# A change to a kernel

A Trainium2 kernel in Tile for eight cores. Each change is traced through the code before it is run; then its result is given, and at the end why.

## The inputs

From the reference program:

~~~python
D_MODEL = 4096
BATCH = 1
SEQ = 256
DEPTH = 1
GRID_W = 64
CTX_LEN = 256
HEAD_DIM = 128
D_ATT = D_MODEL // 2
N_Q_HEADS = D_ATT // HEAD_DIM
N_KV_HEADS = N_Q_HEADS // 4
Q_PER_KV = N_Q_HEADS // N_KV_HEADS
D_KV = N_KV_HEADS * HEAD_DIM
D_LRU = D_MODEL // 2
LRU_BLOCKS = 16
LRU_BLOCK_DIM = D_LRU // LRU_BLOCKS
CONV_WIDTH = 4
CONV_PAD = (2, 1)
LRU_C = 8.0
ROPE_THETA = 10000.0
Q_BLOCK = 128
D_MIX = D_ATT + D_LRU
D_IN = D_ATT + 2 * D_KV + D_ATT + D_LRU + D_LRU
SPLITS = (D_ATT, D_ATT + D_KV, D_ATT + 2 * D_KV, 2 * D_ATT + 2 * D_KV, 2 * D_ATT + 2 * D_KV + D_LRU)
EPS = 1e-6
kernel_name = "hymba_rglru_gqa_dit_layer"
_drawn_inputs = setup_float32
def setup_float32(seed: int = 0) -> dict:
    key = jax.random.key(0)
    ks = jax.random.split(key, 20)
    f32 = jnp.float32
    nrm = lambda k, shape, s: jax.random.normal(k, shape, f32) * s
    a0 = jax.random.uniform(ks[16], (DEPTH, 2, D_LRU), f32, 0.9, 0.999)
    a_base = a0 ** (1.0 / LRU_C)
    lam = jnp.log(a_base) - jnp.log1p(-a_base)
    return {
        "x": nrm(ks[0], (BATCH, SEQ, D_MODEL), 1.0),
        "c": nrm(ks[1], (BATCH, D_MODEL), 1.0),
        "ctx": nrm(ks[2], (BATCH, CTX_LEN, D_MODEL), 1.0),
        "c_ctx": nrm(ks[3], (D_MODEL,), 1.0),
        "w_ada": nrm(ks[4], (DEPTH, D_MODEL, 3 * D_MODEL), D_MODEL ** -0.5),
        "b_ada": nrm(ks[5], (DEPTH, 3 * D_MODEL), 0.01),
        "norm_w": 1.0 + nrm(ks[6], (DEPTH, D_MODEL), 0.01),
        "w_in": nrm(ks[7], (DEPTH, D_MODEL, D_IN), D_MODEL ** -0.5),
        "q_norm_w": 1.0 + nrm(ks[8], (DEPTH, HEAD_DIM), 0.01),
        "k_norm_w": 1.0 + nrm(ks[9], (DEPTH, HEAD_DIM), 0.01),
        "conv_w": nrm(ks[10], (DEPTH, CONV_WIDTH, D_LRU), CONV_WIDTH ** -0.5),
        "conv_b": nrm(ks[11], (DEPTH, D_LRU), 0.01),
        "lru_wa": nrm(ks[12], (DEPTH, 2, LRU_BLOCKS, LRU_BLOCK_DIM, LRU_BLOCK_DIM), LRU_BLOCK_DIM ** -0.5),
        "lru_ba": nrm(ks[13], (DEPTH, 2, D_LRU), 0.01),
        "lru_wx": nrm(ks[14], (DEPTH, 2, LRU_BLOCKS, LRU_BLOCK_DIM, LRU_BLOCK_DIM), LRU_BLOCK_DIM ** -0.5),
        "lru_bx": nrm(ks[15], (DEPTH, 2, D_LRU), 0.01),
        "lru_lambda": lam,
        "out_norm_att": 1.0 + nrm(ks[17], (DEPTH, D_ATT), 0.01),
        "out_norm_lru": 1.0 + nrm(ks[18], (DEPTH, D_LRU), 0.01),
        "w_out": nrm(ks[19], (DEPTH, D_MIX, D_MODEL), D_MIX ** -0.5),
    }
def setup_float32(seed=0):
    import zlib
    import numpy as np
    out = dict(_drawn_inputs(seed))
    spreads = {}
    factors = {'b_ada': 4.221,
     'norm_w': 8.0,
     'q_norm_w': 8.0,
     'k_norm_w': 8.0,
     'conv_b': 8.0,
     'lru_ba': 64.0,
     'lru_bx': 64.0,
     'out_norm_att': 63.911,
     'out_norm_lru': 63.83}
    for name, (base, spread) in spreads.items():
        noise = np.random.default_rng([zlib.crc32(name.encode()), seed]).standard_normal(out[name].shape)
        drawn = base * np.exp(spread * noise) if base else spread * noise
        out[name] = __import__('jax').numpy.asarray(drawn.astype(out[name].dtype))
    for name, factor in factors.items():
        out[name] = (out[name] * factor).astype(out[name].dtype)
    return out
def setup_inputs():
    return {k: jnp.asarray(v).astype(jnp.bfloat16) for k, v in setup_float32(0).items()}
~~~

## The kernel

This version passes the check below.

~~~python
import numpy as np
import ml_dtypes
import concourse.bass as bass
from concourse import mybir
from concourse.libnrt import PhysicalAddress, TRN2_NUM_CORES_PER_NODE
from concourse.kernels.custom_comms.operand import DstId, remote_transfer
from concourse.kernels.custom_comms.subchip_allgather import plan
BF = mybir.dt.bfloat16
F32 = mybir.dt.float32
ALU = mybir.AluOpType
ACT = mybir.ActivationFunctionType
AX = mybir.AxisListType
GROUP = [list(range(8))]
MESH = ("core_a", "core_b", "hbm")
def input_shard_spec():
    return {
        "x": (None, None, MESH),
        "ctx": (None, None, MESH),
        "norm_w": (None, MESH),
        "conv_w": (None, None, MESH),
        "conv_b": (None, MESH),
        "lru_wa": (None, None, MESH, None, None),
        "lru_wx": (None, None, MESH, None, None),
        "lru_ba": (None, None, MESH),
        "lru_bx": (None, None, MESH),
        "lru_lambda": (None, None, MESH),
        "out_norm_att": (None, MESH),
        "out_norm_lru": (None, MESH),
        "w_out": (None, None, MESH),
    }
def rope_consts():
    d = np.arange(128)
    f = 10000.0 ** (-(d % 32) / 32.0)
    tok = np.arange(256)
    pos = np.where(d[:, None] < 64, (tok // 64)[None, :], (tok % 64)[None, :])
    ang = pos * f[:, None]
    cs = np.concatenate([np.cos(ang), np.sin(ang)], axis=1).astype(np.float32)
    rot = np.zeros((128, 128), np.float32)
    for m in range(128):
        if (m % 64) < 32:
            rot[m + 32, m] = -1.0
        else:
            rot[m - 32, m] = 1.0
    return cs, rot
def kernel(tc, ins, outs):
    nc = tc.nc
    cs_np, rot_np = rope_consts()
    ident_d = nc.inline_tensor(np.eye(128).astype(ml_dtypes.bfloat16), name="ident_d")
    cs_d = nc.inline_tensor(cs_np, name="cs_d")
    rot_d = nc.inline_tensor(rot_np.astype(ml_dtypes.bfloat16), name="rot_d")
    NOSYNC = mybir.DependencyInfo(mybir.DependencyClass.NoSync, mybir.DependencyReason.DATA)
    SYNC = mybir.DependencyInfo(mybir.DependencyClass.Sync, mybir.DependencyReason.DATA)
    w_in, w_ada, w_out = ins["w_in"][0], ins["w_ada"][0], ins["w_out"][0]
    b_ada = ins["b_ada"][0]
    with tc.sbuf_pool(name="sb", bufs=1) as sb, tc.psum_pool(name="ps", bufs=1) as ps, \
            tc.manual_schedule(engines={mybir.EngineType.PE, mybir.EngineType.SP, mybir.EngineType.Activation, mybir.EngineType.DVE}):
        loads = []
        pid = nc.sync.partition_id()
        xs = sb.tile([128, 4, 512], BF, name="xs")
        for s, key in enumerate(("x", "ctx")):
            nc.scalar.dma_start(out=xs[:, 2 * s:2 * s + 2, :], in_=ins[key][0].rearrange("(t p) d -> p t d", p=128))
        crow = sb.tile([64, 128], BF, name="crow")
        nc.scalar.dma_start(out=crow[0:32, :], in_=ins["c"][0].rearrange("(r p) -> r p", p=128))
        nc.scalar.dma_start(out=crow[32:64, :], in_=ins["c_ctx"].rearrange("(r p) -> r p", p=128))
        apid = nc.scalar.partition_id()
        def big(out, in_, depth=3):
            i = nc.sync.dma_start(out=out, in_=in_)
            if len(loads) >= depth:
                tc.add_manual_dep(i.ins, loads[-depth].ins.name, SYNC, reason="throttle")
            loads.append(i)
            return i
        def after(later, earlier, info=NOSYNC):
            tc.add_manual_dep(later.ins, earlier.ins.name, info, reason="order")
        wada_t, win_t, wo = {}, {}, {}
        def load_wada(h, q, kind):
            t = sb.tile([128, 8, 256], BF, name="wada", tag="w4", bufs=18)
            big(t[:], w_ada[q * 1024:(q + 1) * 1024, :].rearrange("(k p) c -> p k c", p=128)
                [:, :, bass.ds(pid * 512 + kind * 4096 + h * 256, 256)])
            wada_t[h, q, kind] = t
        COLS = {"kv": (2048, 128), "q": (0, 256), "xl": (5120, 256), "ga": (3072, 256), "gl": (7168, 256)}
        kv_off = 2048 + (pid % 2) * 512 + (pid // 2) * 128
        w_in_v = w_in.rearrange("(r m p) c -> m p r c", m=4, p=128)
        def load_win(h, names, js=(0, 1)):
            for n in names:
                for j in js:
                    off, wd = COLS[n]
                    t = sb.tile([128, 8, wd], BF, name=f"win_{n}{h}{j}", tag="wkv" if wd == 128 else "w4",
                                bufs=4 if wd == 128 else 18)
                    win_t[n, h, j] = t
                    big(t[:], w_in_v[2 * h + j][:, :, bass.ds(kv_off if n == "kv" else pid * wd + off, wd)])
        def load_wo(c, i):
            t = sb.tile([128, 8, 256], BF, name="wo", tag="w4", bufs=18)
            big(t[:], w_out[i * 1024:(i + 1) * 1024, :].rearrange("(k p) c -> p k c", p=128)[:, :, c * 256:(c + 1) * 256])
            wo[c, i] = t
        for q in range(2):
            for kind in range(2):
                load_wada(0, q, kind)
        ident = sb.tile([128, 128], BF, name="ident")
        nc.scalar.dma_start(out=ident[:], in_=ident_d[:])
        prm = sb.tile([48, 128], BF, name="prm")
        R_SH, R_SC, R_GT, R_NW, R_QN, R_KN, R_CW, R_CB = 0, 4, 8, 12, 16, 17, 18, 26
        R_BA, R_BX, R_LM, R_NA, R_NL, N_PRM = 28, 32, 36, 40, 42, 44
        nc.scalar.dma_start(
            out=prm[R_SH:R_SH + 12, :],
            in_=b_ada.rearrange("(m y) -> m y", m=3)[:, bass.ds(apid * 512, 512)].rearrange("m (r p) -> m r p", p=128))
        nc.scalar.dma_start(out=prm[R_NW:R_NW + 4, :], in_=ins["norm_w"][0].rearrange("(r p) -> r p", p=128))
        for row, key in ((R_QN, "q_norm_w"), (R_KN, "k_norm_w")):
            nc.gpsimd.dma_start(out=prm[row:row + 1, :], in_=ins[key][:, :])
        nc.gpsimd.dma_start(out=prm[R_CW:R_CW + 8, :], in_=ins["conv_w"][0].rearrange("k (b p) -> (k b) p", p=128))
        nc.gpsimd.dma_start(out=prm[R_CB:R_CB + 2, :], in_=ins["conv_b"][0].rearrange("(b p) -> b p", p=128))
        for row, key in ((R_BA, "lru_ba"), (R_BX, "lru_bx"), (R_LM, "lru_lambda")):
            nc.gpsimd.dma_start(out=prm[row:row + 4, :], in_=ins[key][0].rearrange("d (b p) -> (d b) p", p=128))
        for row, key in ((R_NA, "out_norm_att"), (R_NL, "out_norm_lru")):
            nc.gpsimd.dma_start(out=prm[row:row + 2, :], in_=ins[key][0].rearrange("(b p) -> b p", p=128))
        ones = sb.tile([128, 128], BF, name="ones")
        nc.vector.memset(ones[:], 1.0)
        pw = sb.tile([128, 4], F32, name="pw")
        nc.vector.memset(pw[:], -0.5)
        for q in range(2, 4):
            for kind in range(2):
                load_wada(0, q, kind)
        def gather(dst, src, stream):
            with tc.collective(replica_groups=GROUP, shared_outs=[dst], sems=1, stream=stream) as cc:
                (recv,) = cc.sems
                cc.remote_dma_broadcast_einops(dst, src, remote_sem=recv, repeat="R p f -> S p R f")
                cc.wait_inc(recv, 16, acquire=[dst])
        def pair_gather(dst, src, stream):
            with tc.collective(replica_groups=GROUP, shared_outs=[dst[:]], sems=2, stream=stream) as cc:
                arrived, passed = cc.sems
                told = cc.remote_sem_update_broadcast(passed).ins
                n = TRN2_NUM_CORES_PER_NODE if plan(2, 0) == plan(2, 1) else 4 * TRN2_NUM_CORES_PER_NODE
                for arm in tc.SwitchCoreId([mybir.EngineType.Pool], n=n):
                    me = plan(2, arm.node_id_4 & 1)[arm.pa.phys]
                    sends = []
                    for w in me.writes:
                        pa = PhysicalAddress.from_phys(w.dst)
                        sends.append(remote_transfer(
                            dst_ids=[DstId(rid=pa.rid, pnc=pa.pnc)], dma_engine_mask=w.engines,
                            remote_sem=arrived.sem, src=src, dst=dst[:, me.rank]))
                    cc.remote_dma_fused(sends)
                cc.wait_inc(arrived, 16, acquire=[dst[:]])
                cc.wait_inc(passed, told.remote_sem_inc(), acquire=[dst[:]])
        def rsqrt(out, in_, scale, eps, n, nm):
            m = sb.tile([128, n], F32, name="ms_" + nm)
            nc.vector.tensor_scalar(out=m[:], in0=in_, scalar1=scale, scalar2=eps, op0=ALU.mult, op1=ALU.add)
            nc.gpsimd.tensor_tensor(out=out, in0=m[:], in1=pw[:, 0:n], op=ALU.pow)
        def diag(out, col, n, nm):
            hi = sb.tile([128, n], BF, name="dhi_" + nm)
            lo = sb.tile([128, n], F32, name="dlo_" + nm)
            split(hi[:], lo[:], col)
            for i in range(n):
                nc.vector.tensor_scalar(out=out[:, i, 0], in0=ident[:], scalar1=col[:, i:i + 1], scalar2=None, op0=ALU.mult)
                nc.vector.tensor_scalar(out=out[:, i, 1], in0=ident[:], scalar1=lo[:, i:i + 1], scalar2=None, op0=ALU.mult)
        def spread(out, d, n):
            for i in range(n):
                for e in range(2):
                    nc.tensor.matmul(out[:, i * 128:(i + 1) * 128], lhsT=ones[:], rhs=d[:, i, e], start=e == 0, stop=e == 1)
        def split(hi, lo, src):
            nc.vector.tensor_copy(out=hi, in_=src)
            nc.vector.tensor_tensor(out=lo, in0=src, in1=hi, op=ALU.subtract)
        ssq = sb.tile([128, 4], F32, name="ssq")
        junk = sb.tile([128, 512], F32, name="junk", tag="dk")
        junk2 = sb.tile([128, 512], F32, name="junk2", tag="kn")
        for t in range(4):
            if t % 2 == 0:
                nc.scalar.activation(out=junk[:], in_=xs[:, t], func=ACT.Square, accum_out=ssq[:, t:t + 1])
            else:
                nc.vector.scalar_tensor_tensor(out=junk2[:], in0=xs[:, t], scalar=1.0, in1=xs[:, t], op0=ALU.mult,
                                               op1=ALU.mult, accum_out=ssq[:, t:t + 1])
        ssq_all = sb.tile([128, 8, 4], F32, name="ssq_all")
        gather(ssq_all[:], ssq[:], "ssq")
        pt = ps.tile([128, 64], BF, name="pt", tag="m", bufs=2)
        nc.tensor.transpose(pt[:], crow[:], ident[0:64, 0:64])
        cT = sb.tile([128, 64], F32, name="cT")
        nc.vector.tensor_copy(out=cT[:], in_=pt[:])
        cth = sb.tile([128, 64], F32, name="cth")
        nc.scalar.activation(out=cth[:], in_=cT[:], func=ACT.Tanh, scale=0.5)
        nc.vector.scalar_tensor_tensor(out=cth[:], in0=cth[:], scalar=1.0, in1=cT[:], op0=ALU.add, op1=ALU.mult)
        sc = sb.tile([128, 32, 4], BF, name="sc")
        cv = cth[:].rearrange("p (s k) -> p s k", s=2)
        sch = sc[:, :, 0:2].rearrange("p k s -> p s k")
        nc.vector.tensor_scalar(out=sch, in0=cv, scalar1=0.5, scalar2=None, op0=ALU.mult)
        nc.vector.scalar_tensor_tensor(out=sc[:, :, 2:4].rearrange("p k s -> p s k"), in0=cv, scalar=0.5, in1=sch,
                                       op0=ALU.mult, op1=ALU.subtract)
        ssum = sb.tile([128, 4], F32, name="ssum")
        nc.vector.reduce_sum(out=ssum[:], in_=ssq_all[:].rearrange("p r t -> p t r"), axis=AX.X)
        rs = sb.tile([128, 4], F32, name="rs")
        rsqrt(rs[:], ssum[:], 1.0 / 4096, 1e-6, 4, "x")
        rhi = sb.tile([128, 4], BF, name="rhi")
        rlo = sb.tile([128, 4], F32, name="rlo")
        split(rhi[:], rlo[:], rs[:])
        drs = sb.tile([128, 4, 2, 128], BF, name="drs")
        for t in range(4):
            nc.vector.tensor_scalar(out=drs[:, t, 0], in0=ident[:], scalar1=rs[:, t:t + 1], scalar2=None, op0=ALU.mult)
            nc.vector.tensor_scalar(out=drs[:, t, 1], in0=ident[:], scalar1=rlo[:, t:t + 1], scalar2=None, op0=ALU.mult)
        xT = sb.tile([128, 4, 512], F32, name="xT", tag="x8")
        def transpose_x(js):
            for j in js:
                px = ps.tile([128, 512], F32, name="px", tag=("ga", "gl")[j % 2])
                for t in range(4):
                    for e in range(2):
                        nc.tensor.matmul(px[:, t * 128:(t + 1) * 128], lhsT=xs[:, t, j * 128:(j + 1) * 128],
                                         rhs=drs[:, t, e], start=t == 0 and e == 0, stop=e == 1, skip_group_check=True)
                nc.scalar.copy(out=xT[:, j], in_=px[:])
        pr = sb.tile([128, 48], F32, name="pr")
        spn = sb.tile([128, 4], F32, name="spn")
        bg = sb.tile([128, 8], F32, name="bg")
        nh = sb.tile([128, 4], F32, name="nh")
        cwd = sb.tile([128, 8, 128], BF, name="cwd")
        def params():
            pt2 = ps.tile([128, 48], BF, name="pt2", tag="m", bufs=2)
            nc.tensor.transpose(pt2[:, 0:N_PRM], prm[0:N_PRM, :], ident[0:N_PRM, 0:N_PRM])
            nc.vector.tensor_copy(out=pr[:, 0:N_PRM], in_=pt2[:, 0:N_PRM])
        def derived_params():
            lam = pr[:, R_LM:R_LM + 4]
            sp1 = sb.tile([128, 4], F32, name="sp1")
            nc.scalar.activation(out=sp1[:], in_=lam, func=ACT.Abs)
            nc.scalar.activation(out=sp1[:], in_=sp1[:], func=ACT.Exp, scale=-1.0)
            nc.scalar.activation(out=sp1[:], in_=sp1[:], func=ACT.Ln, bias=1.0)
            sp4 = sb.tile([128, 4], F32, name="sp4")
            nc.vector.tensor_scalar(out=sp4[:], in0=lam, scalar1=-1.0, scalar2=0.0, op0=ALU.mult, op1=ALU.max)
            nc.vector.tensor_tensor(out=spn[:], in0=sp1[:], in1=sp4[:], op=ALU.add)
            nc.vector.tensor_scalar(out=spn[:], in0=spn[:], scalar1=-4.0, scalar2=None, op0=ALU.mult)
            nc.vector.tensor_scalar(out=bg[:], in0=pr[:, R_BA:R_BA + 8], scalar1=0.5, scalar2=None, op0=ALU.mult)
            nc.vector.tensor_scalar(out=nh[:], in0=pr[:, R_NA:R_NA + 4], scalar1=0.5, scalar2=None, op0=ALU.mult)
            for i in range(8):
                cw = nc.gpsimd.tensor_scalar(out=cwd[:, i], in0=ident[:], scalar1=pr[:, R_CW + i:R_CW + i + 1], scalar2=1.0,
                                        op0=ALU.mult, op1=ALU.mult)
                after(cw, hs_last[0, "act"], SYNC)
        hT, hs_last = {}, {}
        def modulate(h, hooks={}):
            pm = ps.tile([128, 2, 2, 4], F32, name="pm", tag="m", bufs=2)
            first = True
            for q in range(4):
                for kind in range(2):
                    wt = wada_t[h, q, kind]
                    for k in range(8):
                        for jj in range(2):
                            nc.tensor.matmul(pm[:, kind, jj, :], lhsT=wt[:, k, jj * 128:(jj + 1) * 128],
                                             rhs=sc[:, q * 8 + k, :], start=first, stop=(q == 3 and k == 7),
                                             skip_group_check=True)
                            first = False
                if q in hooks:
                    hooks[q]()
            mb = sb.tile([128, 2, 2, 2], F32, name=f"mb{h}")
            for kind in range(2):
                nc.vector.tensor_tensor(
                    out=mb[:, kind], in0=pm[:, kind, :, 0:2],
                    in1=pr[:, 4 * kind + 2 * h:4 * kind + 2 * h + 2].unsqueeze(2).to_broadcast([128, 2, 2]), op=ALU.add)
            nc.vector.tensor_tensor(out=mb[:], in0=mb[:], in1=pm[:, :, :, 2:4], op=ALU.add)
            ma = sb.tile([128, 2, 2], F32, name=f"ma{h}")
            nc.vector.scalar_tensor_tensor(
                out=ma[:], in0=mb[:, 1], scalar=1.0,
                in1=pr[:, R_NW + 2 * h:R_NW + 2 * h + 2].unsqueeze(2).to_broadcast([128, 2, 2]),
                op0=ALU.add, op1=ALU.mult)
            for jj in range(2):
                hs = sb.tile([128, 512], BF, name=f"hs{h}{jj}", tag=f"hs{jj}")
                nc.vector.tensor_scalar(out=hs[:, 0:256], in0=xT[:, 2 * h + jj, 0:256], scalar1=ma[:, jj, 0:1],
                                        scalar2=mb[:, 0, jj, 0:1], op0=ALU.mult, op1=ALU.add)
                hs_last[h, "act"] = hs_last[h, jj] = nc.scalar.activation(out=hs[:, 256:512], in_=xT[:, 2 * h + jj, 256:512], func=ACT.Identity,
                                                         scale=ma[:, jj, 1:2], bias=mb[:, 0, jj, 1:2])
                hT[h, jj] = sb.tile([128, 8, 516], BF, name=f"hT{h}{jj}", tag=f"hT{h}{jj}")[:, :, 0:512]
                gather(hT[h, jj], hs[:], f"h{h}{jj}")
        acc = {}
        def project(h, names, jj, rs=range(8)):
            for r in rs:
                st, sp = h == 0 and jj == 0 and r == 0, h == 1 and jj == 1 and r == 7
                mv = hT[h, jj][:, r, :]
                for n in names:
                    wt = win_t[n[:2] if n[:2] == "xl" else n, h, jj]
                    if n == "kv":
                        nc.tensor.matmul(acc[n][:], lhsT=wt[:, r, :], rhs=mv, start=st, stop=sp, skip_group_check=True)
                    elif n in ("xl0", "xl1"):
                        b = int(n[2])
                        nc.tensor.matmul(acc[n][:], lhsT=wt[:, r, b * 128:(b + 1) * 128], rhs=mv,
                                         start=st, stop=sp, skip_group_check=True)
                    else:
                        for b in range(2):
                            nc.tensor.matmul(acc[n][:, b * 256:(b + 1) * 256], lhsT=wt[:, r, b * 128:(b + 1) * 128],
                                             rhs=mv[:, 0:256], start=st and b == 0, stop=sp, skip_group_check=True)
        L = ("ga", "gl")
        modulate(0, {1: params, 2: lambda: transpose_x((0, 1))})
        load_win(0, ("xl",), (0,))
        load_win(0, ("kv",), (0,))
        load_win(0, ("xl",), (1,))
        load_win(0, ("kv",), (1,))
        load_win(0, ("q", "ga"))
        transpose_x((2, 3))
        derived_params()
        for q in range(4):
            for kind in range(2):
                load_wada(1, q, kind)
        acc.update({n: ps.tile([128, 512], F32, name="a_" + n, tag=n) for n in ("xl0", "xl1", "kv", "q", "ga", "gl")})
        warm = ps.tile([128, 512], F32, name="warm", tag="m", bufs=2)
        for _ in range(8):
            nc.tensor.matmul(warm[:], lhsT=ident[:], rhs=xs[:, 0, :], start=True, stop=True)
        for j in range(2):
            project(0, ("xl0", "xl1"), j)
            project(0, ("kv",), j)
        for n in ("q", "ga"):
            for j in range(2):
                project(0, (n,), j)
        load_win(0, ("gl",))
        modulate(1)
        project(0, ("gl",), 0)
        project(0, ("gl",), 1)
        load_win(1, ("kv",), (0,))
        load_win(1, ("xl",), (0,))
        after(loads[-1], hs_last[1, 0], SYNC)
        load_win(1, ("kv", "xl"), (1,))
        load_win(1, ("q",), (0,))
        project(1, ("kv",), 0)
        project(1, ("xl0",), 0)
        project(1, ("xl1",), 0)
        project(1, ("kv",), 1)
        kvs = sb.tile([128, 512], F32, name="kvs", tag="la3")
        kvs_w = nc.scalar.copy(out=kvs[:], in_=acc["kv"][:])
        kv2 = sb.tile([128, 2, 512], F32, name="kv2", tag="x8")
        pair_gather(kv2, kvs[:], "kv")
        load_win(1, ("q",), (1,))
        after(loads[-1], kvs_w, SYNC)
        cs = sb.tile([128, 2, 256], F32, name="cs")
        nc.sync.dma_start(out=cs[:].rearrange("p a t -> p (a t)"), in_=cs_d[:])
        rot = sb.tile([128, 128], BF, name="rot")
        nc.sync.dma_start(out=rot[:], in_=rot_d[:])
        lw = sb.tile([128, 2, 4, 128], BF, name="lw")
        nc.sync.dma_start(out=lw[:, 0], in_=ins["lru_wa"][0].rearrange("d b i j -> i (d b) j"))
        nc.sync.dma_start(out=lw[:, 1], in_=ins["lru_wx"][0].rearrange("d b i j -> i (d b) j"))
        xp = sb.tile([128, 2, 2, 260], BF, name="xp")
        nc.gpsimd.memset(xp[:], 0.0)
        u = sb.tile([128, 2, 768], BF, name="u")
        qtr = sb.tile([128, 1], F32, name="qtr")
        nc.vector.memset(qtr[:], 0.25)
        za, zx, la, lg, asqr, lm = {}, {}, {}, {}, {}, {}
        def lru_pad(b):
            (nc.scalar.copy if b else nc.vector.tensor_copy)(out=xp[:, b, :, 2:258], in_=acc[f"xl{b}"][:].rearrange("p (s t) -> p s t", s=2))
        def lru_conv(b):
            pc = ps.tile([128, 2, 256], F32, name="pc", tag="m", bufs=2)
            for k in range(4):
                nc.tensor.matmul(pc[:], lhsT=cwd[:, k * 2 + b], rhs=xp[:, b, :, k:k + 256], start=k == 0, stop=k == 3)
            return pc
        def lru_u(b, pc):
            nc.scalar.activation(out=u[:, b, 256:768], in_=pc[:].rearrange("p s t -> p (s t)"), func=ACT.Identity,
                                 bias=pr[:, R_CB + b:R_CB + b + 1])
        def lru_wrap(b):
            nc.gpsimd.tensor_copy(out=u[:, b, 0:256], in_=u[:, b, 512:768])
        def lru_src(i):
            b, d = i % 2, i // 2
            return u[:, b, 0:512] if d == 0 else u[:, b, 256:768]
        def lru_gates(i, tags):
            za[i] = ps.tile([128, 512], F32, name="za", tag=tags[0])
            nc.tensor.matmul(za[i][:], lhsT=lw[:, 0, i], rhs=lru_src(i), start=True, stop=True)
            zx[i] = ps.tile([128, 512], F32, name="zx", tag=tags[1])
            nc.tensor.matmul(zx[i][:], lhsT=lw[:, 1, i], rhs=lru_src(i), start=True, stop=True)
        def lru_act(i, between=lambda: None):
            la[i] = sb.tile([128, 512], F32, name=f"la{i}", tag=f"la{i}")
            nc.scalar.activation(out=la[i][:], in_=za[i][:], func=ACT.Tanh, scale=0.5, bias=bg[:, i:i + 1])
            lg[i] = sb.tile([128, 512], BF, name=f"lg{i}")
            nc.scalar.activation(out=lg[i][:], in_=zx[i][:], func=ACT.Tanh, scale=0.5, bias=bg[:, 4 + i:5 + i])
            between()
            nc.scalar.activation(out=la[i][:], in_=la[i][:], func=ACT.Exp, scale=spn[:, i:i + 1], bias=spn[:, i:i + 1])
            asqr[i] = sb.tile([128, 512], F32, name=f"lb{i}", tag=f"lb{i}")
            nc.gpsimd.tensor_tensor(out=asqr[i][:], in0=la[i][:], in1=la[i][:], op=ALU.mult)
        def lru_g(i):
            nc.vector.scalar_tensor_tensor(out=lg[i][:], in0=lg[i][:], scalar=1.0, in1=lru_src(i), op0=ALU.add, op1=ALU.mult)
        def lru_sqrt(i):
            lm[i] = sb.tile([128, 512], BF, name="lm", tag="lm", bufs=4)
            nc.scalar.activation(out=lm[i][:], in_=asqr[i][:], func=ACT.Sqrt, scale=-0.25, bias=qtr[:, 0:1])
        def lru_scan(i):
            (nc.gpsimd if i % 2 else nc.vector).tensor_tensor(out=lm[i][:], in0=lm[i][:], in1=lg[i][:], op=ALU.mult)
            v = slice(None) if i < 2 else slice(None, None, -1)
            nc.vector.tensor_tensor_scan(out=la[i][:, v], data0=la[i][:, v], data1=lm[i][:, v], initial=0.0,
                                         op0=ALU.mult, op1=ALU.add)
        kraw = kv2[:, 0]
        ksq = sb.tile([128, 512], BF, name="ksq", tag="qt2")
        vraw = sb.tile([128, 512], BF, name="vraw")
        rk = sb.tile([128, 4], F32, name="rk")
        dk = sb.tile([128, 4, 2, 128], BF, name="dk", tag="dk")
        kn = sb.tile([128, 512], F32, name="kn", tag="kn")
        kb = sb.tile([128, 2, 256], BF, name="kb")
        kT = sb.tile([128, 2, 512], BF, name="kT")
        vt = sb.tile([128, 4, 128], BF, name="vt")
        kt1 = kn[:, 0:256]
        kt2 = sb.tile([128, 256], F32, name="kt2")
        qw = sb.tile([128, 512], F32, name="qw")
        qb = sb.tile([128, 2, 512], BF, name="qb")
        qT = sb.tile([128, 2, 512], BF, name="qT")
        sq = sb.tile([128, 4], F32, name="sq")
        qsq = sb.tile([128, 512], BF, name="qsq")
        qt1 = qw[:].rearrange("p (h t) -> p h t", h=2)
        pS, Pb, nb, sm, pP = {}, {}, {}, {}, {}
        PT = sb.tile([128, 2, 4, 256], BF, name="PT", tag="x8")
        def scores(i):
            pS[i] = ps.tile([128, 512], F32, name="pS", tag=("q", "xl1", "kv", "xl0")[i])
            for e, (eq, ek) in enumerate(((0, 0), (1, 0), (0, 1))):
                nc.tensor.matmul(pS[i][:], lhsT=qT[:, eq, i * 128:(i + 1) * 128], rhs=kT[:, ek], start=e == 0, stop=e == 2)
        def row_max(i):
            mx = sb.tile([128, 1], F32, name="mx", tag="mx", bufs=4)
            nc.vector.reduce_max(out=mx[:], in_=pS[i][:], axis=AX.X)
            nb[i] = sb.tile([128, 1], F32, name="nb", tag="nb", bufs=4)
            nc.vector.tensor_scalar(out=nb[i][:], in0=mx[:], scalar1=sq[:, i:i + 1], scalar2=-1.0, op0=ALU.mult, op1=ALU.mult)
        def exp_row(i):
            Pb[i] = sb.tile([128, 512], BF, name="P", tag="P", bufs=4)
            sm[i] = sb.tile([128, 1], F32, name="sm", tag="sm", bufs=4)
            nc.scalar.activation(out=Pb[i][:], in_=pS[i][:], func=ACT.Exp, scale=sq[:, i:i + 1], bias=nb[i][:], accum_out=sm[i][:])
        def norm_row(i):
            rc = sb.tile([128, 1], F32, name="rc", tag="rc", bufs=4)
            nc.vector.reciprocal(out=rc[:], in_=sm[i][:])
            nc.vector.tensor_scalar(out=Pb[i][:], in0=Pb[i][:], scalar1=rc[:], scalar2=None, op0=ALU.mult)
        def transpose_p(i):
            pP[i] = ps.tile([128, 4, 128], BF, name="pP", tag="m", bufs=2)
            for k in range(4):
                nc.tensor.transpose(pP[i][:, k], Pb[i][:, k * 128:(k + 1) * 128], ident[:])
        def copy_p(i):
            nc.vector.tensor_copy(out=PT[:, i // 2, :, (i % 2) * 128:(i % 2) * 128 + 128], in_=pP[i][:])
        def silu_tanh(name):
            t = sb.tile([128, 512], F32, name="st_" + name, tag="qt2")
            nc.scalar.activation(out=t[:], in_=acc[name][:], func=ACT.Tanh, scale=0.5)
            return t
        def silu_mul(name, t):
            o = sb.tile([128, 2, 256], F32, name="sg_" + name)
            nc.vector.scalar_tensor_tensor(out=o[:].rearrange("p b t -> p (b t)"), in0=t[:], scalar=1.0,
                                           in1=acc[name][:], op0=ALU.add, op1=ALU.mult)
            return o
        pay_last = {}
        pay, pay_sum = {}, {}
        def mix_mul(val, sq_b, gate, name, col):
            pay[name] = sb.tile([128, 258], F32, name="pay_" + name)
            mix = pay[name][:, 0:256].bitcast(BF).rearrange("p (b t) -> p b t", b=2)
            for b in range(2):
                pay_last[name] = nc.vector.scalar_tensor_tensor(out=mix[:, b], in0=val[:, b], scalar=nh[:, col + b:col + b + 1],
                                               in1=gate[:, b], op0=ALU.mult, op1=ALU.mult)
        def mix_sum(sq_b):
            pss = ps.tile([128, 2], F32, name="pss", tag="m", bufs=2)
            for t in range(2):
                for b in range(2):
                    nc.tensor.matmul(pss[:, t:t + 1], lhsT=sq_b[:, b, t * 128:(t + 1) * 128], rhs=ones[:, 0:1],
                                     start=b == 0, stop=b == 1)
            return pss
        def mix_send(name, pss):
            pay_sum[name] = nc.vector.tensor_copy(out=pay[name][:, 256:258], in_=pss[:])
            al = sb.tile([128, 8, 258], F32, name="mix_" + name, tag="hT00" if name == "a" else "hT01")[:]
            gather(al, pay[name][:], "mix" + name)
            return al
        def mix_rs(al, name):
            tot = sb.tile([128, 2], F32, name="tot_" + name)
            nc.vector.reduce_sum(out=tot[:], in_=al[:, :, 256:258].rearrange("p r t -> p t r"), axis=AX.X)
            r = sb.tile([128, 2], F32, name="rs_" + name)
            rsqrt(r[:], tot[:], 1.0 / 2048, 1e-6, 2, name)
            return r
        project(1, ("xl0",), 1)
        load_win(1, L)
        wg = []
        for q in range(8):
            t = sb.tile([128, 4, 512], BF, name="wg", tag="w4", bufs=18)
            big(t[:], w_ada[q * 512:(q + 1) * 512, :].rearrange("(k p) c -> p k c", p=128)[:, :, bass.ds(pid * 512 + 8192, 512)])
            wg.append(t)
        lru_pad(0)
        nc.scalar.activation(out=ksq[:], in_=kraw, func=ACT.Square)
        nc.scalar.copy(out=vraw[:], in_=kv2[:, 1])
        project(1, ("q",), 0)
        pks = ps.tile([128, 4], F32, name="pks", tag="m", bufs=2)
        for i in range(4):
            nc.tensor.matmul(pks[:, i:i + 1], lhsT=ksq[:, i * 128:(i + 1) * 128], rhs=ones[:, 0:1], start=True, stop=True)
        rsqrt(rk[:], pks[:], 1.0 / 128, 1e-6, 4, "k")
        project(1, ("xl1",), 1, range(0, 3))
        project(1, ("q",), 1, range(0, 2))
        pc = lru_conv(0)
        lru_u(0, pc)
        lru_wrap(0)
        project(1, ("q",), 1, range(2, 8))
        diag(dk, rk, 4, "k")
        nc.scalar.activation(out=qw[:], in_=acc["q"][:], func=ACT.Identity, scale=pr[:, R_QN:R_QN + 1])
        nc.scalar.activation(out=qsq[:], in_=acc["q"][:], func=ACT.Square)
        split(qb[:, 0], qb[:, 1], qw[:])
        prk = ps.tile([128, 512], F32, name="prk", tag="m", bufs=2)
        spread(prk, dk, 4)
        nc.vector.scalar_tensor_tensor(out=kn[:], in0=prk[:], scalar=pr[:, R_KN:R_KN + 1], in1=kraw,
                                       op0=ALU.mult, op1=ALU.mult)
        split(kb[:, 0], kb[:, 1], kn[:, 0:256])
        nc.gpsimd.tensor_tensor(out=qt1, in0=qt1, in1=cs[:, 0].unsqueeze(1).to_broadcast([128, 2, 256]), op=ALU.mult)
        nc.gpsimd.tensor_tensor(out=kt1, in0=kt1, in1=cs[:, 0], op=ALU.mult)
        lru_gates(2, ("xl0", "kv"))
        lru_act(2)
        project(1, ("xl1",), 1, range(3, 5))
        pv = ps.tile([128, 4, 128], BF, name="pv", tag="m", bufs=2)
        for i in range(4):
            nc.tensor.transpose(pv[:, i], vraw[:, i * 128:(i + 1) * 128], ident[:])
        prot = ps.tile([128, 512], F32, name="prot", tag="q")
        for e in range(2):
            nc.tensor.matmul(prot[:], lhsT=rot[:], rhs=qb[:, e], start=e == 0, stop=e == 1)
        pqs = ps.tile([128, 4], F32, name="pqs", tag="m", bufs=2)
        for i in range(4):
            nc.tensor.matmul(pqs[:, i:i + 1], lhsT=qsq[:, i * 128:(i + 1) * 128], rhs=ones[:, 0:1], start=True, stop=True)
        rsqrt(sq[:], pqs[:], 1.0, 128e-6, 4, "q")
        project(1, ("xl1",), 1, range(5, 6))
        lru_gates(0, ("xl0", "kv"))
        prk2 = ps.tile([128, 256], F32, name="prk2", tag="m", bufs=2)
        for e in range(2):
            nc.tensor.matmul(prk2[:], lhsT=rot[:], rhs=kb[:, e], start=e == 0, stop=e == 1)
        qt2 = sb.tile([128, 2, 256], F32, name="qt2", tag="qt2")
        nc.vector.tensor_tensor(out=qt2[:], in0=prot[:].rearrange("p (h t) -> p h t", h=2),
                                in1=cs[:, 1].unsqueeze(1).to_broadcast([128, 2, 256]), op=ALU.mult)
        nc.vector.tensor_tensor(out=kt2[:], in0=prk2[:], in1=cs[:, 1], op=ALU.mult)
        nc.vector.tensor_tensor(out=qt1, in0=qt1, in1=qt2[:], op=ALU.add)
        nc.vector.tensor_tensor(out=kt1, in0=kt1, in1=kt2[:], op=ALU.add)
        nc.scalar.copy(out=vt[:], in_=pv[:])
        nc.scalar.copy(out=qT[:, 0], in_=qw[:])
        nc.scalar.copy(out=kT[:, 0], in_=kn[:])
        lru_act(0)
        nc.vector.tensor_tensor(out=qT[:, 1], in0=qw[:], in1=qT[:, 0], op=ALU.subtract)
        nc.vector.tensor_tensor(out=kT[:, 1], in0=kn[:], in1=kT[:, 0], op=ALU.subtract)
        project(1, ("xl1",), 1, range(6, 8))
        lru_pad(1)
        project(1, ("ga",), 0)
        order = (0, 2, 3, 1)
        for i in order:
            scores(i)
        for i in order:
            row_max(i)
            exp_row(i)
        pc = lru_conv(1)
        lru_u(1, pc)
        lru_wrap(1)
        for i in order:
            norm_row(i)
        project(1, ("ga",), 1, range(0, 3))
        transpose_p(0)
        project(1, ("ga",), 1, range(3, 5))
        transpose_p(2)
        copy_p(0)
        copy_p(2)
        lru_gates(3, ("q", "xl1"))
        lru_gates(1, ("kv", "xl0"))
        lru_act(3)
        project(1, ("ga",), 1, range(5, 6))
        transpose_p(3)
        transpose_p(1)
        copy_p(3)
        copy_p(1)
        project(1, ("ga",), 1, range(6, 8))
        tga = silu_tanh("ga")
        po = ps.tile([128, 2, 256], F32, name="po", tag="q")
        for hd in range(2):
            for k in range(4):
                nc.tensor.matmul(po[:, hd], lhsT=vt[:, k], rhs=PT[:, hd, k], start=k == 0, stop=k == 3)
        asq = sb.tile([128, 2, 256], BF, name="asq")
        lru_act(1, lambda: nc.scalar.activation(out=asq[:], in_=po[:], func=ACT.Square))
        ga = silu_mul("ga", tga)
        lru_g(2)
        mix_mul(po[:], asq, ga, "a", 0)
        pg = ps.tile([128, 4, 2], F32, name="pg", tag="m", bufs=2)
        def gl_gate(q):
            project(1, ("gl",), q // 4, range(2 * (q % 4), 2 * (q % 4) + 2))
            for k in range(4):
                for j in range(4):
                    nc.tensor.matmul(pg[:, j], lhsT=wg[q][:, k, j * 128:(j + 1) * 128], rhs=sc[:, q * 4 + k, 0::2],
                                     start=(q == 0 and k == 0 and j == 0), stop=(q == 7 and k == 3), skip_group_check=True)
        gl_gate(0)
        a_all = mix_send("a", mix_sum(asq))
        lru_sqrt(2)
        lru_sqrt(0)
        lru_sqrt(3)
        lru_sqrt(1)
        lru_g(0)
        lru_g(3)
        lru_g(1)
        lru_scan(2)
        lru_scan(0)
        lru = sb.tile([128, 2, 256], F32, name="lru")
        nc.gpsimd.tensor_tensor(out=lru[:, 0], in0=la[0][:, 256:512], in1=la[2][:, 0:256], op=ALU.add)
        for q in range(1, 8):
            gl_gate(q)
        tgl = silu_tanh("gl")
        lru_scan(3)
        lru_scan(1)
        for half in range(2):
            for c in range(2):
                for i in range(2):
                    if (half, c) == (1, 1) or (half, c, i) == (1, 0, 1):
                        continue
                    load_wo(c, 2 * half + i)
                    if half == 0 and c == 1 and i == 0:
                        after(loads[-1], pay_last["a"], SYNC)
                        after(loads[-1], pay_sum["a"], SYNC)
        nc.vector.tensor_tensor(out=lru[:, 1], in0=la[1][:, 256:512], in1=la[3][:, 0:256], op=ALU.add)
        lsq = sb.tile([128, 2, 256], BF, name="lsq")
        nc.scalar.activation(out=lsq[:], in_=lru[:], func=ACT.Square)
        gl = silu_mul("gl", tgl)
        mix_mul(lru[:], lsq, gl, "l", 2)
        o_all = [sb.tile([128, 2, 8, 256], BF, name=f"o_all{c}", tag=("x8", "hT10")[c]) for c in range(2)]
        out_v = outs[0][0].rearrange("t (r c d) -> c t r d", r=8, c=2)
        def out_mm(dst, al, c, t, base, rs=range(8)):
            for r in rs:
                for b in range(2):
                    k = base + r * 2 + b
                    nc.tensor.matmul(dst[:], lhsT=al[:, r, b * 256 + t * 128:b * 256 + (t + 1) * 128],
                                     rhs=wo[c, k // 8][:, k % 8, :], start=(r == 0 and b == 0),
                                     stop=(r == 7 and b == 1), skip_group_check=True)
        tags = iter(("xl1", "xl0", "kv", "q", "ga", "gl", "xl1", "xl0"))
        base_t = {c: sb.tile([128, 2, 256], F32, name=f"base{c}", tag=f"lb{1 + c}") for c in range(2)}
        pa = {}
        def att_mm(c, t, rs=range(8)):
            if (c, t) not in pa:
                pa[c, t] = ps.tile([128, 256], F32, name="pa", tag=next(tags))
            out_mm(pa[c, t], a_all[:, :, 0:256].bitcast(BF), c, t, 0, rs)
        def att_base(c, t):
            nc.vector.scalar_tensor_tensor(out=base_t[c][:, t], in0=pa[c, t][:], scalar=rs_a[:, t:t + 1],
                                           in1=gate[:, c * 256:(c + 1) * 256], op0=ALU.mult, op1=ALU.mult)
            nc.gpsimd.tensor_tensor(out=base_t[c][:, t], in0=base_t[c][:, t], in1=xs[:, t, c * 256:(c + 1) * 256],
                                    op=ALU.add)
        def lru_mm(c, t):
            pl = ps.tile([128, 256], F32, name="pl", tag=next(tags))
            out_mm(pl, l_all[:, :, 0:256].bitcast(BF), c, t, 16)
            o1 = sb.tile([128, 256], F32, name="o1", tag="o1", bufs=2)
            nc.vector.scalar_tensor_tensor(out=o1[:], in0=pl[:], scalar=rs_l[:, t:t + 1], in1=gate[:, c * 256:(c + 1) * 256],
                                           op0=ALU.mult, op1=ALU.mult)
            ob = sb.tile([128, 256], BF, name=f"ob{c}{t}")
            nc.vector.tensor_tensor(out=ob[:], in0=o1[:], in1=base_t[c][:, t], op=ALU.add)
            oall = o_all[c][:, t]
            gather(oall, ob[:], f"o{c}{t}")
            nc.sync.dma_start(out=out_v[c, t * 128:(t + 1) * 128], in_=oall)
        att_mm(0, 0)
        att_mm(0, 1, range(0, 4))
        l_all = mix_send("l", mix_sum(lsq))
        load_wo(0, 3)
        after(loads[-1], pay_last["l"], SYNC)
        after(loads[-1], pay_sum["l"], SYNC)
        load_wo(1, 2)
        load_wo(1, 3)
        att_mm(0, 1, range(4, 8))
        gcol = sb.tile([128, 4], F32, name="gcol")
        nc.vector.tensor_tensor(out=gcol[:], in0=pg[:, :, 0], in1=pr[:, R_GT:R_GT + 4], op=ALU.add)
        nc.vector.tensor_tensor(out=gcol[:], in0=gcol[:], in1=pg[:, :, 1], op=ALU.add)
        dg = sb.tile([128, 4, 2, 128], BF, name="dg", tag="dk")
        diag(dg, gcol, 4, "g")
        rs_a = mix_rs(a_all, "a")
        att_mm(1, 0)
        pgb = ps.tile([128, 512], F32, name="pgb", tag="m", bufs=2)
        spread(pgb, dg, 4)
        gate = sb.tile([128, 512], F32, name="gate", tag="lb0")
        nc.scalar.copy(out=gate[:], in_=pgb[:])
        att_base(0, 0)
        att_base(0, 1)
        rs_l = mix_rs(l_all, "l")
        lru_mm(0, 0)
        att_base(1, 0)
        lru_mm(0, 1)
        att_mm(1, 1)
        att_base(1, 1)
        lru_mm(1, 0)
        lru_mm(1, 1)
~~~

## The check

Each version is built for the chip and then run in the instruction-level simulator with its race detector on. The run must end, and the outputs must be finite and agree with the reference within bounds. A version can fail by a data race, a semaphore race, a deadlock, NaN or inf, wrong values, a read of memory that it has not written, or a refusal by the build. The simulator fills memory that was never written with NaN and refuses most reads of bytes that still belong to an earlier tile. Tile gives a tile its slot at its first write; tiles of one tag take their slots in the order in which the code first writes them, while other ready work may be reordered; a deadlock over slots is found when the kernel is built. The race detector takes semaphore waits and drains, with what follows from them, as order. Queue order serves between TensorE's matmuls and transposes, except in the row-tile case below; on another engine it does not order a compute instruction's write after an earlier compute instruction's read, whatever the distance. It also counts as data races, when nothing orders them, two engines on one PSUM bank and 32-partition quadrant, reads included; two matmuls from different row tiles of one tiling mode into one bank and quadrant; and two Pool instructions in which different Q7 cores both read or both write the same 16 partitions, the cores being counted from each operand's start partition. A wait on an engine's compute instruction covers its earlier compute instructions. Most reads of SBUF or PSUM bytes last written under another tensor's name are refused, padding included.

## Change 1, to the kernel above

~~~diff
--- before.py
+++ after.py
@@ -31,9 +31,7 @@
 def rope_consts():
     d = np.arange(128)
     f = 10000.0 ** (-(d % 32) / 32.0)
-    tok = np.arange(256)
-    pos = np.where(d[:, None] < 64, (tok // 64)[None, :], (tok % 64)[None, :])
-    ang = pos * f[:, None]
+    ang = np.arange(64)[None, :] * f[:, None]
     cs = np.concatenate([np.cos(ang), np.sin(ang)], axis=1).astype(np.float32)
     rot = np.zeros((128, 128), np.float32)
     for m in range(128):
@@ -301,6 +299,16 @@
             for j in range(2):
                 project(0, (n,), j)
         load_win(0, ("gl",))
+        csc = sb.tile([128, 2, 64], F32, name="csc", tag="qt2")
+        nc.scalar.dma_start(out=csc[:].rearrange("p a t -> p (a t)"), in_=cs_d[:])
+        rot = sb.tile([128, 128], BF, name="rot")
+        nc.scalar.dma_start(out=rot[:], in_=rot_d[:])
+        cs = sb.tile([128, 2, 256], F32, name="cs")
+        nc.gpsimd.tensor_copy(out=cs[0:64].rearrange("p a (g w) -> p a g w", w=64),
+                              in_=csc[0:64, :, 0:4].unsqueeze(3).to_broadcast([64, 2, 4, 64]))
+        for a in range(2):
+            nc.gpsimd.tensor_copy(out=cs[64:128, a].rearrange("p (g w) -> p g w", w=64),
+                                  in_=csc[64:128, a].unsqueeze(1).to_broadcast([64, 4, 64]))
         modulate(1)
         project(0, ("gl",), 0)
         project(0, ("gl",), 1)
@@ -309,6 +317,8 @@
         after(loads[-1], hs_last[1, 0], SYNC)
         load_win(1, ("kv", "xl"), (1,))
         load_win(1, ("q",), (0,))
+        lw = sb.tile([128, 2, 4, 128], BF, name="lw")
+        nc.sync.dma_start(out=lw[:, 0], in_=ins["lru_wa"][0].rearrange("d b i j -> i (d b) j"))
         project(1, ("kv",), 0)
         project(1, ("xl0",), 0)
         project(1, ("xl1",), 0)
@@ -319,12 +329,6 @@
         pair_gather(kv2, kvs[:], "kv")
         load_win(1, ("q",), (1,))
         after(loads[-1], kvs_w, SYNC)
-        cs = sb.tile([128, 2, 256], F32, name="cs")
-        nc.sync.dma_start(out=cs[:].rearrange("p a t -> p (a t)"), in_=cs_d[:])
-        rot = sb.tile([128, 128], BF, name="rot")
-        nc.sync.dma_start(out=rot[:], in_=rot_d[:])
-        lw = sb.tile([128, 2, 4, 128], BF, name="lw")
-        nc.sync.dma_start(out=lw[:, 0], in_=ins["lru_wa"][0].rearrange("d b i j -> i (d b) j"))
         nc.sync.dma_start(out=lw[:, 1], in_=ins["lru_wx"][0].rearrange("d b i j -> i (d b) j"))
         xp = sb.tile([128, 2, 2, 260], BF, name="xp")
         nc.gpsimd.memset(xp[:], 0.0)
@@ -362,7 +366,7 @@
             asqr[i] = sb.tile([128, 512], F32, name=f"lb{i}", tag=f"lb{i}")
             nc.gpsimd.tensor_tensor(out=asqr[i][:], in0=la[i][:], in1=la[i][:], op=ALU.mult)
         def lru_g(i):
-            nc.vector.scalar_tensor_tensor(out=lg[i][:], in0=lg[i][:], scalar=1.0, in1=lru_src(i), op0=ALU.add, op1=ALU.mult)
+            (nc.vector if i else nc.gpsimd).scalar_tensor_tensor(out=lg[i][:], in0=lg[i][:], scalar=1.0, in1=lru_src(i), op0=ALU.add, op1=ALU.mult)
         def lru_sqrt(i):
             lm[i] = sb.tile([128, 512], BF, name="lm", tag="lm", bufs=4)
             nc.scalar.activation(out=lm[i][:], in_=asqr[i][:], func=ACT.Sqrt, scale=-0.25, bias=qtr[:, 0:1])
@@ -489,11 +493,12 @@
         prot = ps.tile([128, 512], F32, name="prot", tag="q")
         for e in range(2):
             nc.tensor.matmul(prot[:], lhsT=rot[:], rhs=qb[:, e], start=e == 0, stop=e == 1)
+        project(1, ("xl1",), 1, range(5, 8))
         pqs = ps.tile([128, 4], F32, name="pqs", tag="m", bufs=2)
         for i in range(4):
             nc.tensor.matmul(pqs[:, i:i + 1], lhsT=qsq[:, i * 128:(i + 1) * 128], rhs=ones[:, 0:1], start=True, stop=True)
         rsqrt(sq[:], pqs[:], 1.0, 128e-6, 4, "q")
-        project(1, ("xl1",), 1, range(5, 6))
+        project(1, ("ga",), 0, range(0, 1))
         lru_gates(0, ("xl0", "kv"))
         prk2 = ps.tile([128, 256], F32, name="prk2", tag="m", bufs=2)
         for e in range(2):
@@ -510,9 +515,8 @@
         lru_act(0)
         nc.vector.tensor_tensor(out=qT[:, 1], in0=qw[:], in1=qT[:, 0], op=ALU.subtract)
         nc.vector.tensor_tensor(out=kT[:, 1], in0=kn[:], in1=kT[:, 0], op=ALU.subtract)
-        project(1, ("xl1",), 1, range(6, 8))
         lru_pad(1)
-        project(1, ("ga",), 0)
+        project(1, ("ga",), 0, range(1, 8))
         order = (0, 2, 3, 1)
         for i in order:
             scores(i)
@@ -540,23 +544,25 @@
         copy_p(1)
         project(1, ("ga",), 1, range(6, 8))
         tga = silu_tanh("ga")
+        asq = sb.tile([128, 2, 256], BF, name="asq")
+        pg = ps.tile([128, 4, 2], F32, name="pg", tag="m", bufs=2)
+        def gl_gate(q, n=2):
+            project(1, ("gl",), q // 4, range(2 * (q % 4) + 2 - n, 2 * (q % 4) + 2))
+            for k in range(4):
+                for j in range(4):
+                    nc.tensor.matmul(pg[:, j], lhsT=wg[q][:, k, j * 128:(j + 1) * 128], rhs=sc[:, q * 4 + k, 0::2],
+                                     start=(q == 0 and k == 0 and j == 0), stop=(q == 7 and k == 3), skip_group_check=True)
+        project(1, ("gl",), 0, range(0, 1))
         po = ps.tile([128, 2, 256], F32, name="po", tag="q")
         for hd in range(2):
             for k in range(4):
                 nc.tensor.matmul(po[:, hd], lhsT=vt[:, k], rhs=PT[:, hd, k], start=k == 0, stop=k == 3)
-        asq = sb.tile([128, 2, 256], BF, name="asq")
         lru_act(1, lambda: nc.scalar.activation(out=asq[:], in_=po[:], func=ACT.Square))
         ga = silu_mul("ga", tga)
         lru_g(2)
         mix_mul(po[:], asq, ga, "a", 0)
-        pg = ps.tile([128, 4, 2], F32, name="pg", tag="m", bufs=2)
-        def gl_gate(q):
-            project(1, ("gl",), q // 4, range(2 * (q % 4), 2 * (q % 4) + 2))
-            for k in range(4):
-                for j in range(4):
-                    nc.tensor.matmul(pg[:, j], lhsT=wg[q][:, k, j * 128:(j + 1) * 128], rhs=sc[:, q * 4 + k, 0::2],
-                                     start=(q == 0 and k == 0 and j == 0), stop=(q == 7 and k == 3), skip_group_check=True)
-        gl_gate(0)
+        gl_gate(0, 1)
+        gl_gate(1, 1)
         a_all = mix_send("a", mix_sum(asq))
         lru_sqrt(2)
         lru_sqrt(0)
@@ -569,20 +575,17 @@
         lru_scan(0)
         lru = sb.tile([128, 2, 256], F32, name="lru")
         nc.gpsimd.tensor_tensor(out=lru[:, 0], in0=la[0][:, 256:512], in1=la[2][:, 0:256], op=ALU.add)
-        for q in range(1, 8):
+        project(1, ("gl",), 0, range(2, 3))
+        for q in range(2, 8):
             gl_gate(q)
         tgl = silu_tanh("gl")
         lru_scan(3)
         lru_scan(1)
-        for half in range(2):
-            for c in range(2):
-                for i in range(2):
-                    if (half, c) == (1, 1) or (half, c, i) == (1, 0, 1):
-                        continue
-                    load_wo(c, 2 * half + i)
-                    if half == 0 and c == 1 and i == 0:
-                        after(loads[-1], pay_last["a"], SYNC)
-                        after(loads[-1], pay_sum["a"], SYNC)
+        for c, i in ((0, 0), (0, 1), (1, 0), (1, 1), (0, 2)):
+            load_wo(c, i)
+            if (c, i) == (0, 1):
+                after(loads[-1], pay_last["a"], SYNC)
+                after(loads[-1], pay_sum["a"], SYNC)
         nc.vector.tensor_tensor(out=lru[:, 1], in0=la[1][:, 256:512], in1=la[3][:, 0:256], op=ALU.add)
         lsq = sb.tile([128, 2, 256], BF, name="lsq")
         nc.scalar.activation(out=lsq[:], in_=lru[:], func=ACT.Square)
@@ -609,11 +612,14 @@
                                            in1=gate[:, c * 256:(c + 1) * 256], op0=ALU.mult, op1=ALU.mult)
             nc.gpsimd.tensor_tensor(out=base_t[c][:, t], in0=base_t[c][:, t], in1=xs[:, t, c * 256:(c + 1) * 256],
                                     op=ALU.add)
-        def lru_mm(c, t):
-            pl = ps.tile([128, 256], F32, name="pl", tag=next(tags))
-            out_mm(pl, l_all[:, :, 0:256].bitcast(BF), c, t, 16)
+        pl = {}
+        def lru_mm(c, t, rs=range(8)):
+            if (c, t) not in pl:
+                pl[c, t] = ps.tile([128, 256], F32, name="pl", tag=next(tags))
+            out_mm(pl[c, t], l_all[:, :, 0:256].bitcast(BF), c, t, 16, rs)
+        def emit(c, t):
             o1 = sb.tile([128, 256], F32, name="o1", tag="o1", bufs=2)
-            nc.vector.scalar_tensor_tensor(out=o1[:], in0=pl[:], scalar=rs_l[:, t:t + 1], in1=gate[:, c * 256:(c + 1) * 256],
+            nc.vector.scalar_tensor_tensor(out=o1[:], in0=pl[c, t][:], scalar=rs_l[:, t:t + 1], in1=gate[:, c * 256:(c + 1) * 256],
                                            op0=ALU.mult, op1=ALU.mult)
             ob = sb.tile([128, 256], BF, name=f"ob{c}{t}")
             nc.vector.tensor_tensor(out=ob[:], in0=o1[:], in1=base_t[c][:, t], op=ALU.add)
@@ -640,13 +646,17 @@
         spread(pgb, dg, 4)
         gate = sb.tile([128, 512], F32, name="gate", tag="lb0")
         nc.scalar.copy(out=gate[:], in_=pgb[:])
+        att_mm(1, 1)
         att_base(0, 0)
+        rs_l = mix_rs(l_all, "l")
         att_base(0, 1)
-        rs_l = mix_rs(l_all, "l")
-        lru_mm(0, 0)
+        for rs in (range(0, 4), range(4, 8)):
+            for t in range(2):
+                lru_mm(0, t, rs)
         att_base(1, 0)
-        lru_mm(0, 1)
-        att_mm(1, 1)
+        emit(0, 0)
         att_base(1, 1)
-        lru_mm(1, 0)
-        lru_mm(1, 1)
+        emit(0, 1)
+        for t in range(2):
+            lru_mm(1, t)
+            emit(1, t)
~~~

### Trace

1. The hunks, in order.
 - `rope_consts`: `ang` becomes [128,64] and `cs_d` [128,128].
 - New block before `modulate(1)`: `csc` (tag "qt2"), `rot` on the ACT DMA queue, and `cs` filled by three Pool copies, two of them on partitions 64..127.
 - `lw` and the load of `lw[:,0]` move up on SP; the old cs/rot loads go.
 - `lru_g(0)` moves to Pool.
 - "xl1" rows 5..7 and "ga" row 0 move on PE.
 - `pg`, `asq` and `gl_gate` move up, with new row ranges.
 - The `load_wo` loop is flattened and its SYNC edges move to (0,1).
 - `lru_mm` is split from `emit`, and the tail is reordered over the PSUM tags.

2. Are the table values kept? For d<64 the old position was tok//64, in 0..3. `csc[0:64, :, 0:4].unsqueeze(3).to_broadcast([64, 2, 4, 64])` puts column g at tokens 64g..64g+63. For d>=64 it was tok%64, and `csc[64:128, a].unsqueeze(1)` repeats 64 columns four times. Token 130 gives g=2, w=2 in both forms. `csc` holds 2*64 = 128 elements per row, equal to a row of `cs_d`. All 128 partitions and both halves of `cs` are written, so no NaN comes from here.

3. Slot of `csc`: tag "qt2", 512 B in a 2 KiB slot. The later tenants are `ksq`, `qt2` and the `st_` tiles. `ksq` is written by ACT from `kv2`, and must wait for the Pool copies to release `csc`. Those copies need only the csc DMA, which sits ahead on the ACT queue. There is no cycle. SBUF does not grow.

4. Pool neighbours of the copies. The Pool compute traced just before is `cw = nc.gpsimd.tensor_scalar(out=cwd[:, i], in0=ident[:], ...)`, eight times on all 128 partitions. Cores counted from start partition 0 place core 4 on 64..79 and core 7 on 112..127. The new copy `out=cs[64:128, a]...`, `in_=csc[64:128, a]...` starts at 64, so its core 0 takes 64..79 and core 3 takes 112..127. Different cores thus read, and also write, the same 16-partition groups in the two instructions. The bytes differ (`ident`/`cwd` against `csc`/`cs`), but the check's rule names partitions, reads included.

5. Is there a wait that orders the two? The copy waits for the csc DMA. That DMA is issued by ACT after `derived_params`, whose ACT ops (Abs, Exp, Ln) read `pr` and `sp1`; none waits on `cwd`. The `cwd` ops wait the other way, on `hs_last[0, "act"]`. The first reader of `cwd` is `lru_conv(0)`, far later. No tensor is shared between `cwd` and `cs`, so a dependency from overlapping bytes does not arise. The Trainium skill's GPSIMD page says core k starts instruction N+1 once its own share of N is done, and nothing synchronises the cores but a semaphore wait or the instruction's own implementation. Pool order alone therefore leaves `cwd` i=7 unordered with the copies a=0 and a=1. Pool is outside `manual_schedule`, but swapping them adds no wait either.

6. Other Pool neighbours. The first copy `cs[0:64]` uses cores 0..3 on 0..63, as a full instruction does, and the pair a=0, a=1 shares one mapping; those close. The later `qt1 * cs` reads on cores 4..7 what cores 0..3 wrote. `kt1` waits on DVE's `kn`, which goes back to the Pool `pow` for `rk`. If that `pow` follows the copies, a wait covers them. `xp` memset, full width, may sit near the copies too; its place is the scheduler's.

7. `lru_g(0)` on Pool: all operands are SBUF, `lg[0]` and `u[:, 0, 0:512]`, so the PSUM ban is not met. `lru_scan(0)` on DVE reads `lg[0]` across engines, which Tile tracks. Whether this opcode is accepted on Pool the Trainium skill does not say.

8. PE rows. "xl1": 0-2, 3-4, 5-7, complete before `lru_pad(1)`. "ga" half 0: 0, then 1-7. "gl" half 0: 0; `gl_gate(0,1)` gives range(1,2); `gl_gate(1,1)` gives range(3,4); then 2; q=2 gives 4-5; q=3 gives 6-7. Half 1 follows in q=4..7, with stop on r=7 last. `pg` starts only at q=0,k=0,j=0. The first-write order in "m" remains pP, pg, pss. Sums are complete.

9. `load_wo`: the old loop yields (0,0),(0,1),(1,0),(1,1),(0,2), identical to the new list. Counted over tag "w4", the wo tiles are the 41st to 48th; with 18 slots the 41st reuses the 23rd, gl of half 0, already consumed. The moved SYNC edges point to DVE work whose PE inputs need ga, gl, wg[0] and wg[1], all loaded earlier on SP. No deadlock follows.

10. Tail tags: pa(0,0) xl1, pa(0,1) xl0, pa(1,0) kv, pa(1,1) q, pl(0,0) ga, pl(0,1) gl, pl(1,0) xl1, pl(1,1) xl0. q last held `po`, read by `mix_mul`; ga and gl were read by `silu_mul`; xl1 and xl0 are freed by `att_base(0,0)` and `att_base(0,1)`, both ahead of their reuse. The interleaved halves of `lru_mm(0, t)` lie in two banks, with start only at r=0. `rs_l` precedes `emit`. Gathers keep the order o00, o01, o10, o11.

11. Values, slots and PSUM close. What stays open is the core mapping: Pool copies starting at partition 64 beside full-width Pool instructions, with no printed wait between. By the stated rule that is a data race on any schedule that leaves them unordered. The remaining doubt is whether the builder adds a wait for shifted Pool operands, which the printed lines do not show. The forecast is a data race between `cwd` and the `cs[64:128]` copies.

Verdict before the run: it fails with a data race (chance of passing: 30 in 100).

### Result

The version was refused by the build.

~~~text
ValueError: I-1360: Engine Pool is invalid for TensorScalarPtr instruction. Must be DVE. A scalar_tensor_tensor runs only on the Vector engine (DVE), and the compiler refuses the program. Use nc.vector.scalar_tensor_tensor
~~~

## Trying a fix

The build refuses a `scalar_tensor_tensor` on Pool: the error for instruction I-1360 calls it a TensorScalarPtr and says that only DVE runs it. One printed line issues one there. The change rewrote `lru_g` as `(nc.vector if i else nc.gpsimd).scalar_tensor_tensor(...)`, so `lru_g(0)` picks `nc.gpsimd`, while `lru_g(2)`, `lru_g(3)` and `lru_g(1)` stay on DVE. Step 7 checked the operands' memory and left the opcode open. A repair has to form (lg + 1) * u with opcodes that Pool takes. Going back to `nc.vector` would do, but would give up the move to Pool. The unchanged kernel already runs `tensor_scalar` (for `cwd`) and `tensor_tensor` (in `lru_scan`) on Pool, so those two, in place on `lg[0]`, keep it. All other printed `scalar_tensor_tensor` calls name `nc.vector`.

~~~diff
--- before.py
+++ after.py
@@ -367,5 +367,9 @@
             nc.gpsimd.tensor_tensor(out=asqr[i][:], in0=la[i][:], in1=la[i][:], op=ALU.mult)
         def lru_g(i):
-            (nc.vector if i else nc.gpsimd).scalar_tensor_tensor(out=lg[i][:], in0=lg[i][:], scalar=1.0, in1=lru_src(i), op0=ALU.add, op1=ALU.mult)
+            if i:
+                nc.vector.scalar_tensor_tensor(out=lg[i][:], in0=lg[i][:], scalar=1.0, in1=lru_src(i), op0=ALU.add, op1=ALU.mult)
+            else:
+                nc.gpsimd.tensor_scalar(out=lg[i][:], in0=lg[i][:], scalar1=1.0, scalar2=1.0, op0=ALU.add, op1=ALU.mult)
+                nc.gpsimd.tensor_tensor(out=lg[i][:], in0=lg[i][:], in1=lru_src(i), op=ALU.mult)
         def lru_sqrt(i):
             lm[i] = sb.tile([128, 512], BF, name="lm", tag="lm", bufs=4)
~~~

Both Pool opcodes already pass in this kernel, so the error should go. The pair adds one BF16 rounding of lg + 1, no larger in kind than that of `lg` itself, and no SBUF. Both start at partition 0, so their cores match. The refusal may have hidden the race of steps 4 and 5: the `cs[64:128]` copies beside full-width Pool work such as `cwd`, with no printed wait. That doubt keeps the chance near even. Chance of passing: 48 in 100.

The patched version passed the check.

The run confirms that Pool takes the `tensor_scalar` and `tensor_tensor` pair and that the outputs stay within bounds; the version was not run on a chip. The patch cures the fault for the check and keeps `lru_g(0)` on Pool. It gives up the single fused instruction and adds one BF16 rounding of lg + 1. The race that the forecast feared was not reported. The printed code shows no other place to mend.

## Why change 1 failed

The deciding rule is the build's own, stated in its message: the kind of instruction together with the engine is enough to refuse a program, whatever the operands, dtypes or order. Before the change the body of `lru_g` named `nc.vector` for every `i`, so no such pair arose.

On a chip. The build refuses this version, so no program exists and nothing reaches a chip.

The trace in hindsight. Step 7 stood at the right line. It checked that `lg[0]` and `u[:, 0, 0:512]` are in SBUF and that the scan's read is tracked, then raised the question of the opcode, and step 11 dropped it. The printed kernel held a hint: its Pool compute uses `tensor_tensor`, `tensor_scalar`, `tensor_copy` and `memset`, while every `scalar_tensor_tensor` is on `nc.vector`. The change was the first to put that op on Pool, and a build refusal comes before any race.

Steps 4, 5 and 11 forecast a race between the `cwd` instructions and the `cs[64:128]` copies. The core mapping there is right and the hazard is real, but step 5 concluded, from printed lines alone, that nothing orders them, and the patched run does not bear that out. The patched version keeps those copies, and its run reported no race; which wait or placement separates them is not printed.

Step 9's count holds: 40 earlier "w4" tiles, so `wo` starts at the 41st.

To carry over. When a change moves an instruction to another engine, check first that the engine accepts that kind of instruction: `scalar_tensor_tensor` must stay on the Vector engine or be split into ops that Pool takes, and an op the kernel never issues on Pool deserves a firm doubt in the forecast.
